# A change to a kernel

A Trainium2 kernel in raw Bass. Each change is traced through the code before it is run; then its result is given, and at the end why.

## The inputs

From the reference program:

~~~python
D_MODEL = 1024
BATCH = 1
SEQ = 256
DEPTH = 1
M_HEADS = 4
M_HEAD_DIM = 128
M_WIDTH = M_HEADS * M_HEAD_DIM
M_CONV = 4
M_CHUNK = 64
A_HEADS = 8
A_HEAD_DIM = 64
A_WIDTH = A_HEADS * A_HEAD_DIM
MOBA_BLOCK = 256
MOBA_TOPK = 3
Q_BLOCK = 64
ROPE_THETA = 10000.0
D_FF = ((8 * D_MODEL + 3 * 256 - 1) // (3 * 256)) * 256
N_MOD = 6
IN_SPLITS = (M_WIDTH, M_WIDTH, M_WIDTH, M_WIDTH, M_HEADS, M_HEADS, A_WIDTH, A_WIDTH, A_WIDTH, D_MODEL, D_MODEL)
D_IN = 4 * M_WIDTH + 2 * M_HEADS + 3 * A_WIDTH + 2 * D_MODEL
F_GATE_OFFSET = 4 * M_WIDTH + M_HEADS
RMS_EPS = 1e-6
POOL_WINDOWS = (2, 4, 8, 16)
N_POOL_GROUPS = len(POOL_WINDOWS)
POOL_GROUP_DIM = D_MODEL // 8
POOL_WIDTH = N_POOL_GROUPS * POOL_GROUP_DIM
SSD_WIDTH = D_MODEL
SSD_HEAD_DIM = 64
SSD_HEADS = SSD_WIDTH // SSD_HEAD_DIM
SSD_GROUPS = 2
HEADS_PER_GROUP = SSD_HEADS // SSD_GROUPS
SSD_STATE = 128
SSD_CONV = 4
SSD_CHUNK = 128
CONV_DIM = SSD_WIDTH + 2 * SSD_GROUPS * SSD_STATE
PEER_HEADS = 8
D_KEY = 256
def setup_inputs(seed=0):
    out = dict(first_inputs(seed))
    for name, value in second_inputs(seed + 1).items():
        if name != "x":
            out[name + "_2"] = value
    return out
def setup_inputs(seed=0):
    import zlib
    import numpy as np
    out = dict(_drawn_inputs(seed))
    spreads = {}
    factors = {'ada_b': 2.704,
     'norm1_g': 8.0,
     'norm2_g': 7.099,
     'conv_b': 64.0,
     'm_norm_g': 8.0,
     'norm_mix_2': 6.003,
     'norm_ffn_2': 22.064,
     'pool_b_2': 8.0,
     'pool_scale_2': 3.61,
     'conv_b_2': 21.836,
     'd_skip_2': 200.0,
     'ssd_norm_2': 36.118,
     'norm_final_2': 25.711}
    for name, (base, spread) in spreads.items():
        noise = np.random.default_rng([zlib.crc32(name.encode()), seed]).standard_normal(out[name].shape)
        drawn = base * np.exp(spread * noise) if base else spread * noise
        out[name] = jnp.asarray(drawn.astype(out[name].dtype))
    for name, factor in factors.items():
        out[name] = (out[name] * factor).astype(out[name].dtype)
    return out
~~~

## The kernel

This version passes the check below. Parts that the changes do not touch are left out, as marked.

~~~python
from contextlib import ExitStack, contextmanager
import concourse.bass as bass
from concourse import mybir
F32 = mybir.dt.float32
F32R = mybir.dt.float32r
I32 = mybir.dt.int32
U32 = mybir.dt.uint32
ALU = mybir.AluOpType
ACT = mybir.ActivationFunctionType
AX = mybir.AxisListType
P = 128
T = 256
NT = T // P
D = 1024
# ... lines 15 to 20 left out
SH, SP = 16, 64
# ... lines 22 to 39 left out
for _name, _width in (
    ("ada_b", 48), ("norm1", 8), ("norm2", 8), ("normf", 8), ("b_feat", Z_N), ("conv_w", 32), ("conv_b", 8),
    ("m_norm", 4), ("ada_b2", 48), ("norm_mix", 8), ("norm_ffn", 8), ("norm_final", 8), ("pool_b", 4),
# ... lines 43 to 47 left out
STREAM = (("gates", 1), ("tok", 16), ("feat", 28), ("proj", 8), ("wout", 8), ("gateup", 44), ("down", 22),
          ("dt", 1), ("win2", 24), ("wout2", 12), ("query", 16), ("expert_down", 128), ("expert_up", 128))
# ... lines 50 to 52 left out
RING_A = (("ssq1", 1), ("mixers", 48), ("ssq2", 1), ("gate", 22),
          ("ssqf", 1), ("ssq_mix", 1), ("win2", 20), ("ssd_decay", 20), ("ssq_ssd", 1), ("ssq_ffn", 1), ("query", 16),
          ("experts", 128), ("expert_up", 4), ("ssq_final", 1))
RING_D = (("gates", 1), ("tok", 8), ("gate_cols", 1), ("attn_scores", 8), ("m_decay", 4), ("m_scores", 4),
          ("m_out", 4), ("ymT", 4), ("proj", 16), ("wout", 8), ("up", 22), ("down", 4), ("dt", 1), ("dt_cols", 1),
# ... lines 58 to 62 left out
    for name, count in stages:
# ... lines 64 to 86 left out
def repeat(eng, times, per):
    before = {c: c.n for c in per}
    with eng.Fori(0, times) as i:
        for c, k in per.items():
            c.loop = i * k
        yield i
    for c, k in per.items():
        assert c.n - before[c] == k, (c.n - before[c], k)
        c.loop, c.n = None, before[c] + k * times
class Own:
    def __init__(self, eng, sem):
        self.eng, self.sem, self.count = eng, sem, Count()
# ... lines 99 to 104 left out
        self.pe, self.psum, self.ready, self.drained, self.count = pe, psum, ready, drained, Count()
# ... lines 106 to 116 left out
        self.eng, self.psum, self.ready, self.drained, self.count = eng, psum, ready, drained, Count()
# ... lines 118 to 126 left out
def two_mixers_program(nc, x, c, c_2, pos, cols_in, bias_tok, pool_w, keys, ada, ada2, gates, tok, feat, proj,
                       wout, gateup, down, dt, win2, wout2, query, expert_down, expert_up, out):
    with ExitStack() as ctx:
# ... lines 130 to 212 left out
        after = ADA_SLOTS * D + 2 * D
# ... lines 214 to 245 left out
        r_i, r_f, r_abs, r_e, r_u, r_t, r_l, r_s = [row(i) for i in range(8)]
        small = part(late, 2048, 256)
        m_cols = part(small, 0, 2, MH, NT)
        mx = part(small, 16, 16)
        nmx = part(small, 32, 16)
        sums = part(small, 48, 16)
        rsums = part(small, 64, 16)
        m_stat = part(small, 80, 5, NT * MH)
        s_cols = part(small, 128, 2, NT, SH)
        a_col = part(small, 192, 2)
        posf = part(small, 200, 2)
        rinv = sb("rinv", [P, T])
        rms = sb("rms", [P, T])
        pos_i = sb("pos_i", [P, NT], I32)
        scores = part(arena, 28672, NT, 2 * QH, NK)
        eq = part(arena, 28672, TOPK, NT * QH, TOPK)
        iota_k = rms[:, P:2 * P]
        top_v = part(late, 0, NT * QH, TOPK)
        pick_a = part(late, 256, NT * QH, TOPK)
        pick_b = part(late, 512, NT * QH, TOPK)
        idx = part(late, 768, NT * QH, 2, TOPK)
        picked = part(late, 1280, 3, NT * QH * TOPK)
        picksT = part(late, 0, 3, T)
        late_act = part(late, 768, 4, T)
        work = part(spare, 0, NT, 2, NK)
        work2 = part(spare, 512, NT, NK)
        i16 = part(spare, 768, NT, 3, TOPK).bitcast(U32)
        v16 = part(spare, 864, NT, 2, TOPK)
        cand = part(spare, 1024, NT, TOPK, TOPK)
        cand2 = part(spare, 1536, NT, TOPK * TOPK)
        pick_ab = part(rinv, 0, NT * QH, TOPK).bitcast(U32)
        pick_u = part(mask_st, 0, NT * QH, TOPK).bitcast(U32)
        ONEHOTS = 4
        hot = part(spare, 0, ONEHOTS, 2, NK)
        def col(name, j=0, n=1, parts=P):
            a, w = COLS[name]
            assert j + n <= w
            return cols[0:parts, a + j:a + j + n]
        def sel(h, heads):
            return ident[0:heads, h:h + 1].broadcast_to([heads, P])
        raw_full = [sem(f"raw_full{s}") for s in range(SLOTS)]
        ada_full = [sem(f"ada_full{s}") for s in range(ADA_SLOTS)]
        hi_ready, lo_ready, half_used, ada_used = sem("hi_ready"), sem("lo_ready"), sem("half_used"), sem("ada_used")
        a_ready, a_drained = sem("a_ready"), sem("a_drained")
        d_ready, d_drained = sem("d_ready"), sem("d_drained")
        block = ctx.enter_context(nc.Block())
        @block.sync
        def _(sp):
            sp.dma_start(cols[:, :], cols_in[:, :]).then_inc(sem("cols_in"), 16)
            sp.dma_start(c_row[:, 0, :], c.broadcast_to([P, D])).then_inc(sem("c_in"), 16)
            units, adas = Count(), Count()
            def load(src):
                n = units.n
                units.n += 1
                if n >= SLOTS:
                    v = 2 * (n - SLOTS) + 2
                    sp.wait_ge(lo_ready, v if units.loop is None else units.loop * 2 + v)
                sp.dma_start(raw[:, n % SLOTS * 1024:(n % SLOTS + 1) * 1024], src).then_inc(raw_full[n % SLOTS], 16)
            def load_ada(src):
                n = adas.n
                adas.n += 1
                if n >= ADA_SLOTS:
                    sp.wait_ge(ada_used, adas.value(ADA_SLOTS))
                sp.dma_start(ada_ring[:, n % ADA_SLOTS, :], src).then_inc(ada_full[n % ADA_SLOTS], 16)
            def stream(src, n, beside=None):
                turns, rest = divmod(n, 4)
                with repeat(sp, turns, {units: 4, adas: 4} if beside else {units: 4}) as i:
                    for j in range(4):
                        load(src(i * 4 + j))
                        if beside:
                            load_ada(beside(i * 4 + j))
                for j in range(turns * 4, n):
                    load(src(j))
            for j in range(ADA_SLOTS):
                load_ada(ada[j])
            sp.dma_start(xT[:, :, :], x[:, :, :]).then_inc(sem("x_in"), 16)
            load(gates[0])
# ... lines 323 to 357 stand in the diff
            sp.dma_start(out[:, :, :], mT[:, :, :]).then_inc(sem("out_stored"), 16)
            sp.wait_ge(sem("out_stored"), 16)
        @block.gpsimd
        def _(pool):
            own = Own(pool, sem("pool_own"))
            own(nc.gpsimd.memset(ident[:, :], 0.0))
            own(nc.gpsimd.affine_select(out=ident[:, :], in_=ident[:, :], compare_op=ALU.not_equal, fill=1.0,
                                        base=0, pattern=[[-1, P]], channel_multiplier=1))
            own(nc.gpsimd.memset(mask_ts[:, :], 0.0))
            own(nc.gpsimd.memset(mask_st[:, :], 0.0))
            own(nc.gpsimd.affine_select(out=mask_ts[:, P:T], in_=mask_ts[:, P:T], compare_op=ALU.is_ge, fill=FAR,
                                        base=0, pattern=[[-1, P]], channel_multiplier=1))
            own(nc.gpsimd.affine_select(out=mask_st[:, 0:P], in_=mask_st[:, 0:P], compare_op=ALU.is_ge, fill=FAR,
                                        base=0, pattern=[[1, P]], channel_multiplier=-1))
            nc.gpsimd.memset(ones[:, :], 1.0).then_inc(sem("consts"), 1)
            halves = Count()
            with repeat(pool, UNITS // 4, {halves: 8}):
                for _ in range(8):
                    n = halves.n
                    halves.n += 1
                    pool.wait_ge(hi_ready, halves.value())
                    s = n % SLOTS
                    nc.gpsimd.tensor_tensor(w_lo[:, s * HALF:(s + 1) * HALF], raw[:, n % 8 * HALF:(n % 8 + 1) * HALF],
                                            w_hi[:, s * HALF:(s + 1) * HALF].bitcast(F32),
                                            ALU.subtract).then_inc(lo_ready, 1)
        @block.scalar
        def _(act):
            A = Empty(act, psA, a_ready, a_drained)
            own = Own(act, sem("act_own"))
            def silu_c(k):
                act.wait_ge(sem("c_in"), 16 * (k + 1))
                nc.scalar.activation(c_row[:, k, :], c_row[:, k, :], ACT.Silu).then_inc(sem("c_act"), 1)
            silu_c(0)
            halves = Count()
            def next_stage():
                next_stage.n += 1
            next_stage.n = 0
            def split_half():
                n = halves.n
                halves.n += 1
                if n >= SLOTS:
                    act.wait_ge(half_used, halves.value(SLOTS) + next_stage.n)
                if n % 2 == 0:
                    at = 16 * (n // 8 + 1)
                    act.wait_ge(raw_full[n // 2 % SLOTS], at if halves.loop is None else halves.loop * 2 + at)
                nc.scalar.copy(w_hi[:, n % SLOTS * HALF:(n % SLOTS + 1) * HALF],
                               raw[:, n % 8 * HALF:(n % 8 + 1) * HALF]).then_inc(hi_ready, 1)
            def split(n_units=1):
                for _ in range(2 * n_units):
                    split_half()
            def root(src, sq, width, ready):
                for k in range(KC // 2):
                    act.wait_ge(*ready(k))
                    nc.scalar.activation(sq[:, 2 * k:2 * k + 2, :], src[:, 2 * k:2 * k + 2, :],
                                         ACT.Square).then_inc(sem("sq_ready"), 1)
                b = A.bank()
                A.free(nc.scalar.activation(rms[:, :], b[:, 0:T], ACT.Sqrt, bias=eps[:, 0:1], scale=1.0 / width))
            def norm_modulated(sq, shifts, ready):
                root(xT[:, :, :], sq, D, ready)
                for j in range(KC):
                    norm_modulated.n += 1
                    act.wait_ge(sem("xn_ready"), norm_modulated.n)
                    nc.scalar.activation(h_hi[:, j, :], sq[:, j, :], ACT.Identity, bias=shifts[:, j:j + 1],
                                         scale=1.0).then_inc(sem("h_hi"), 1)
            norm_modulated.n = 0
            split(1)
            act.wait_ge(sem("eps_set"), 1)
            norm_modulated(xn, mods[:, 0, 0:KC], lambda k: (sem("x_in"), 16))
            def log1p_exp(k):
                n = MH if k == 0 else SH
                act.wait_ge(sem("row_abs"), k + 1)
                nc.scalar.activation(r_e[0:n, :], r_abs[0:n, :], ACT.Exp, scale=-1.0).then_inc(sem("row_exp"), 1)
                if k == 0:
                    split(1)
                act.wait_ge(sem("row_u"), k + 1)
                nc.scalar.activation(r_l[0:n, :], r_u[0:n, :], ACT.Ln).then_inc(sem("row_ln"), 1)
            split(2)
# ... lines 435 to 443 left out
            with repeat(act, 3, {halves: 8}):
                split(4)
            next_stage()
            with repeat(act, 2, {A.count: 4, halves: 8}) as i:
# ... lines 448 to 519 left out
            norm_modulated(xn, mods[:, 0, 3 * KC:4 * KC], lambda k: (d_drained, D_AT["wout"] + 2 * k + 2))
# ... lines 521 to 530 left out
            with repeat(act, 5, {A.count: 4, halves: 16}) as i:
# ... lines 532 to 536 left out
            with repeat(act, 5, {halves: 8}):
                split(4)
            split(2)
            root(xT[:, :, :], xn2, D, lambda k: (d_drained, D_AT["down"] + k + 1))
# ... lines 541 to 546 left out
            with repeat(act, XBC // 4, {A.count: 4, halves: 8}) as i:
# ... lines 548 to 597 left out
            with repeat(act, EARLY // 4, {A.count: 4, halves: 8}) as i:
# ... lines 599 to 601 left out
            with repeat(act, 2, {A.count: 4, halves: 8}) as i:
# ... lines 603 to 606 left out
            with repeat(act, (P - LATE - EARLY) // 4 - 2, {A.count: 4, halves: 8}) as i:
# ... lines 608 to 620 left out
            with repeat(act, LATE // 4 - 1, {A.count: 4, halves: 8, late_n: 4}):
# ... lines 622 to 633 left out
            with repeat(act, (P - 4) // 4, {halves: 8}) as i:
# ... lines 635 to 641 left out
        def _(dve):
# ... lines 643 to 649 left out
            ada_n = Count()
            def ada_block(which, j):
                n = ada_n.n
                ada_n.n += 1
                s = n % ADA_SLOTS
                at = 16 * (n // ADA_SLOTS + 1)
                dve.wait_ge(ada_full[s], at if ada_n.loop is None else ada_n.loop * 4 + at)
                V.scalar_tensor_tensor(out=ada_ring[:, s, :], in0=ada_ring[:, s, :], scalar=1.0,
                                       in1=c_row[:, which, :], op0=ALU.mult, op1=ALU.mult,
                                       accum_out=mods[:, which, bass.ds(j, 1)]).then_inc(ada_used, 1)
            def ada_bias(which, lo, hi, bias, blocks):
                dve.wait_ge(ada_used, blocks)
                own(V.tensor_tensor(mods[:, which, lo * KC:hi * KC], mods[:, which, lo * KC:hi * KC],
                                    col(bias, lo * KC, (hi - lo) * KC), ALU.add))
# ... lines 664 to 691 left out
            with repeat(dve, 3, {ada_n: 4}) as i:
                for j in range(4):
                    ada_block(0, i * 4 + j)
            inverse_root("ssq1")
            for j in range(12, 16):
                ada_block(0, j)
            ada_bias(0, 0, 2, "ada_b", 16)
# ... lines 699 to 726 left out
            dve.wait_ge(sem("pos_in"), 16)
            own(V.tensor_copy(posf, pos_i[:, :]))
            for t in range(NT):
                own(V.tensor_scalar(trig[:, 2, t, :], col("inv_freq", 0, 32), posf[:, t:t + 1], None, ALU.mult))
            ang = trig[:, 2, :, :]
            for k, quarter in ((0, 0.25), (1, 0.0)):
                r = trig[:, k, :, :]
                own(V.tensor_scalar(trig[:, 3, :, :], ang, 1.0 / 6.283185307179586, quarter, ALU.mult, ALU.add))
                own(V.tensor_scalar(trig[:, 3, :, :], trig[:, 3, :, :], MAGIC, -MAGIC, ALU.add, ALU.add))
                for n, piece in enumerate(TWO_PI):
                    own(V.scalar_tensor_tensor(out=r, in0=trig[:, 3, :, :], scalar=-piece, in1=ang if n == 0 else r,
                                               op0=ALU.mult, op1=ALU.add))
                if quarter:
                    own(V.tensor_scalar(r, r, 1.5707963267948966, None, ALU.add))
                last = V.tensor_scalar(r, r, PI_BELOW, -PI_BELOW, ALU.min, ALU.max)
                if k == 0:
                    own(last)
            last.then_inc(sem("angles"), 1)
            dve.wait_ge(sem("b_tok_in"), 16)
            def other_mods(first):
                for j in range(first, first + 4):
                    ada_block(0, j)
            for b in range(2):
                for t in range(NT):
                    Dr.free(V.tensor_tensor(toks[:, t, b * 512:(b + 1) * 512], Dr.bank(), b_tok[:, b, :], ALU.add),
                            settle=True)
                other_mods(16 + 4 * b)
            dve.wait_ge(sem("trig"), 1)
            for t in range(NT):
                halves = toks[:, t, 0:1024].rearrange("p (h z d) -> p z h d", z=2, d=32)
                cos = trig[:, 0, t, :].unsqueeze(1).broadcast_to([P, 16, 32])
                sin = trig[:, 1, t, :].unsqueeze(1).broadcast_to([P, 16, 32])
                for z in range(2):
                    V.tensor_tensor(turn[:, 0, z, :, :], halves[:, z, :, :], cos, ALU.mult)
                    own(V.tensor_tensor(turn[:, 1, z, :, :], halves[:, z, :, :], sin, ALU.mult))
                V.tensor_tensor(halves[:, 0, :, :], turn[:, 0, 0, :, :], turn[:, 1, 1, :, :],
                                ALU.subtract).then_inc(sem("roped"), 1)
                V.tensor_tensor(halves[:, 1, :, :], turn[:, 0, 1, :, :], turn[:, 1, 0, :, :],
                                ALU.add).then_inc(sem("roped"), 1)
                dve.wait_ge(sem("roped"), 2 * t + 2)
            for t in range(NT):
                Dr.free(V.tensor_tensor(v_tok[:, t, :], Dr.bank(), b_tok[:, 2, :], ALU.add))
            other_mods(24)
            for t in range(NT):
                Dr.free(V.tensor_tensor(v_ext[:, t, :, 0:MD], Dr.bank().rearrange("p (h d) -> p h d", h=MH),
                                        b_tok[:, 3, :].rearrange("p (h d) -> p h d", h=MH), ALU.add))
            def convs(j, src, dst, weights, ready, first):
                w = COLS[weights][0]
                for back in range(CONV):
                    for k in range(4):
                        tap = cols[:, bass.ds(j * CONV + (w + k * CONV + CONV - 1 - back), 1)]
                        if back == 0:
                            dve.wait_ge(a_drained, j + (first + k + 1))
                            ins = V.tensor_scalar(dst[:, j + k, :], src[:, j + k, :], tap, None, ALU.mult)
                        else:
                            dve.wait_ge(own.sem, own.count.value(3 if back < CONV - 1 else 3 - k))
                            ins = V.scalar_tensor_tensor(out=dst[:, j + k, back:T], in0=src[:, j + k, 0:T - back],
                                                         scalar=tap, in1=dst[:, j + k, back:T],
                                                         op0=ALU.mult, op1=ALU.add)
                        if back < CONV - 1:
                            ins.then_inc(own.sem, 1)
                            own.count.n += 1
                        else:
                            ins.then_inc(ready, 1)
            with repeat(dve, 2 * MH // 4, {own.count: 4 * (CONV - 1), ada_n: 4}) as i:
                for k in range(4):
                    ada_block(0, i * 4 + (k + 28))
                convs(i * 4, zT, convT, "conv_w", sem("conv_ready"), A_AT["mixers"])
            b = Dr.bank()
            Dr.free(V.tensor_copy(m_cols.rearrange("p k h t -> p k t h"),
                                  b[:, 0:16].rearrange("p (k t h) -> p k t h", k=2, t=NT)), settle=True)
            dve.sem_inc(sem("m_cols"), 1)
            dve.wait_ge(sem("c_act"), 2)
            for h in range(AH):
                b = Dr.bank()
                own(V.tensor_tensor_reduce(probs[:, h, 0:P], b[:, 0:P], mask_ts[:, P:T], 1.0, LOWEST,
                                           ALU.add, ALU.max, mx[:, 2 * h:2 * h + 1]))
# ... lines 804 to 810 stand in the diff
            for h in range(MH):
                b = Dr.bank()
# ... lines 813 to 819 stand in the diff
                for t in range(NT):
                    p = probs[:, h, 0:P] if t == 0 else probs[:, h, P:3 * P]
                    k = h * NT + t
                    V.tensor_scalar(p, p, rsums[:, k:k + 1], None, ALU.mult).then_inc(sem("probs"), 1)
            for h in range(MH):
# ... lines 825 to 835 stand in the diff
            own(V.tensor_tensor(m_stat[:, 0, :], m_stat[:, 0, :], m_cols[:, 1, :, :].rearrange("p h t -> p (h t)"),
                                ALU.max))
            own(V.reciprocal(m_stat[:, 1, :], m_stat[:, 0, :]))
            own(V.tensor_tensor(nd[:, :, 0:MD], nd[:, :, 0:MD],
                                m_stat[:, 1, :].unsqueeze(2).broadcast_to([P, NT * MH, MD]), ALU.mult))
            for k in range(NT * MH):
                own(V.tensor_tensor_reduce(xn[:, 0, 0:MD], nd[:, k, 0:MD], nd[:, k, 0:MD], 1.0, 0.0,
                                           ALU.mult, ALU.add, m_stat[:, 2, k:k + 1]))
            dve.sem_inc(sem("m_ms"), 1)
            dve.wait_ge(sem("m_rms"), 1)
            own(V.reciprocal(m_stat[:, 4, :], m_stat[:, 3, :]))
            V.tensor_tensor(nd[:, :, 0:MD], nd[:, :, 0:MD],
                            m_stat[:, 4, :].unsqueeze(2).broadcast_to([P, NT * MH, MD]),
                            ALU.mult).then_inc(sem("m_normed"), 1)
            dve.wait_ge(sem("sig_ready"), 1)
            for h in range(MH):
                Dr.free(V.scalar_tensor_tensor(out=ymT[:, h, :], in0=Dr.bank()[:, 0:T], scalar=col("m_norm", h),
                                               in1=zT[:, Z_MO + h, :], op0=ALU.mult, op1=ALU.mult))
            dve.wait_ge(d_drained, D_AT["ymT"] + MH)
            for n, j in enumerate((4, 5, 6, 7, 0, 1, 2, 3)):
                dve.wait_ge(sem("y_hi"), n + 1)
                lower(y_lo[:, j, :], ymT[:, j, :] if j < MH else yaT[:, j - MH, :], y_hi[:, j, :], "y_lo")
            def lower_m(j):
                dve.wait_ge(sem("m_hi"), j + 1)
                lower(h_lo[:, j, :], mT[:, j, :], h_hi[:, j, :], "m_lo")
            dve.wait_ge(sem("sig_ready"), 4)
            for j in range(KC):
# ... lines 863 to 869 stand in the diff
            lower_m(KC - 1)
            ada_bias(0, 2, 3, "ada_b", 24)
            def residual(j, bank, gate_col):
                return V.scalar_tensor_tensor(out=xT[:, j, :], in0=bank, scalar=gate_col[:, j:j + 1],
                                              in1=xT[:, j, :], op0=ALU.mult, op1=ALU.add)
            def residual_all(gate_col):
                for k in range(BANKS):
                    b = Dr.bank()
# ... lines 878 to 887 stand in the diff
            def f_lower(j):
                dve.wait_ge(sem("f_hi"), j + 1)
                lower(f_lo[:, j, :], fT[:, j, :], f_hi[:, j, :], "f_lo")
            def up_chunk(j, behind=True):
                b = Dr.bank()
                dve.wait_ge(a_drained, j + (A_AT["gate"] + 1))
                Dr.free(V.tensor_tensor(fT[:, j, :], b[:, 0:T], fT[:, j, :], ALU.mult))
                if behind:
# ... lines 896 to 909 stand in the diff
            dve.wait_ge(sem("x_normed"), KC)
            gains(1, 0, 1, "norm_mix")
            norm_modulated("ssq_mix", xn2, scale_cols[:, 0, :], mods[:, 1, 0:KC])
            gains(1, 1, 4, "norm_ffn")
            S = slice(0, SH)
            own(V.memset(r_s[S, :], 0.0))
            Dr.free(V.tensor_scalar(r_f[S, :], Dr.bank()[S, 0:T], col("dt_bias", parts=SH), None, ALU.add),
                    settle=True)
            log1p_exp(1, SH)
            own(V.scalar_tensor_tensor(out=r_i[S, :], in0=r_f[S, :], scalar=0.0, in1=r_l[S, :],
                                       op0=ALU.max, op1=ALU.add))
            dve.wait_ge(sem("a_exp"), 1)
            own(V.tensor_scalar(r_t[S, :], r_i[S, :], a_col[S, 0:1], -1.0, ALU.mult, ALU.mult))
            V.tensor_tensor_scan(r_u[S, :], r_t[S, :], r_s[S, :], 0.0, ALU.add, ALU.add).then_inc(sem("dt_rows"), 1)
            with repeat(dve, XBC // 4, {own.count: 4 * (CONV - 1)}) as i:
                convs(i * 4, z2T, xbcT, "conv_w2", sem("conv2_ready"), A_AT["win2"])
            own(V.memset(inv_t[:, 0, :], 1.0))
            own(V.tensor_tensor_scan(inv_t[:, 1, :], inv_t[:, 0, :], inv_t[:, 0, :], 0.0, ALU.add, ALU.max))
            own(V.memset(pool_a[:, :, 0:16], 0.0))
            own(V.memset(pool_b[:, :, 0:16], 0.0))
            own(V.reciprocal(inv_t[:, 0, :], inv_t[:, 1, :]))
            b = Dr.bank()
            V.tensor_scalar(s_cols[:, 0, :, :].rearrange("p t h -> p (t h)"), b[:, 0:2 * SH], -1.0, None, ALU.mult)
            Dr.free(V.tensor_copy(s_cols[:, 1, :, :].rearrange("p t h -> p (t h)"), b[:, 2 * SH:4 * SH]), settle=True)
            for j in range(4):
                t, side = divmod(j, 2)
                Dr.free(V.tensor_copy(xs_tok[:, t, side * 512:(side + 1) * 512], Dr.bank()))
            for g in range(SG):
                Dr.free(V.tensor_copy(cbT[:, g, :], Dr.bank()[:, 0:3 * P]), settle=True)
            def ssd_weights(h):
                g = h // (SH // SG)
                dve.wait_ge(a_drained, decay_bank(h) + 1)
                for s, (a, e) in enumerate(((0, T), (T, 3 * P))):
                    w = ssd_w[:, h % 4, a:e]
                    V.scalar_tensor_tensor(out=w, in0=w, scalar=s_cols[:, 1, s, h:h + 1], in1=cbT[:, g, a:e],
                                           op0=ALU.mult, op1=ALU.mult).then_inc(sem("ssd_w"), 1)
            def ssd_out(j):
                Dr.free(V.scalar_tensor_tensor(out=mixT[:, NPOOL + j, :], in0=xbcT[:, j, :], scalar=col("d_skip", j),
                                               in1=Dr.bank()[:, 0:T], op0=ALU.mult, op1=ALU.add), settle=True)
                V.tensor_tensor(mixT[:, NPOOL + j, :], mixT[:, NPOOL + j, :], z2T[:, Z2_Z + j, :],
                                ALU.mult).then_inc(sem("ssd_y"), 1)
            bufs = [pool_a, pool_b]
            def pool_sums(g):
                if g == 0:
                    dve.wait_ge(a_drained, pool_bank(NPOOL - 1) + 1)
                    own(V.tensor_copy(pool_a[:, :, 16:PADDED], z2T[:, Z2_POOL:Z2_POOL + NPOOL, :]))
                w = POOLS[g] // 2
                a, b = bufs[g % 2], bufs[(g + 1) % 2]
                own(V.tensor_tensor(b[:, g:NPOOL, 16:PADDED], a[:, g:NPOOL, 16:PADDED],
                                    a[:, g:NPOOL, 16 - w:PADDED - w], ALU.add))
            def pool_means():
                wins = [bufs[(g + 1) % 2][:, g, 16:PADDED] for g in range(NPOOL)]
                for g, win in enumerate(wins):
                    own(V.scalar_tensor_tensor(out=win, in0=inv_t[:, 0, :], scalar=1.0 / POOLS[g], in1=win,
                                               op0=ALU.max, op1=ALU.mult))
                    V.tensor_tensor(win, win, z2T[:, Z2_POOL + g, :], ALU.subtract).then_inc(sem("pooled"), 1)
            dve.wait_ge(sem("xbc"), XBC)
            for j in range(KC):
                ssd_weights(2 * j)
                ssd_weights(2 * j + 1)
                if j >= 1:
                    ssd_out(j - 1)
                if j >= KC - NPOOL:
                    pool_sums(j - (KC - NPOOL))
            ssd_out(KC - 1)
            pool_means()
            for g in range(NPOOL):
                Dr.free(V.tensor_scalar(mixT[:, g, :], Dr.bank()[:, 0:T], col("pool_b", g), col("pool_scale", g),
                                        ALU.add, ALU.mult))
            def lower_mix(j):
                dve.wait_ge(sem("mix_hi"), j + 1)
                lower(mix_lo[:, j, :], mixT[:, j, :], mix_hi[:, j, :], "mix_lo")
            for j in range(NPOOL):
                lower_mix(j)
            inverse_root("ssq_ssd")
            for j in range(KC + 1):
                if j < KC:
                    y = mixT[:, NPOOL + j, :]
                    V.scalar_tensor_tensor(out=y, in0=y, scalar=col("ssd_norm", j), in1=rinv[:, :], op0=ALU.mult,
                                           op1=ALU.mult).then_inc(sem("ssd_normed"), 1)
                if j >= 1:
                    lower_mix(NPOOL + j - 1)
            residual_all(mods[:, 1, 2 * KC:3 * KC])
            norm_modulated("ssq_ffn", xn2, scale_cols[:, 1, :], mods[:, 1, 3 * KC:4 * KC])
# ... lines 994 to 999 stand in the diff
                    dve.wait_ge(own.sem, own.count.value(1))
                    dve.sem_inc(sem("top_steps"), 1)
                    fn(t).then_inc(own.sem, 1)
                    own.count.n += 1
            def top16(vals, ids, src, spare):
                step(lambda t: V.max(vals(t)[:, 0:8], src(t)))
                step(lambda t: V.max_index(ids(t)[:, 0:8], vals(t)[:, 0:8], src(t)))
                step(lambda t: V.match_replace(spare(t), vals(t)[:, 0:8], src(t), LOWEST))
                step(lambda t: V.max(vals(t)[:, 8:16], spare(t)))
                step(lambda t: V.max_index(ids(t)[:, 8:16], vals(t)[:, 8:16], spare(t)))
            flat = scores.rearrange("p t j n -> p (t j) n")
            with repeat(dve, QH, {own.count: NT * 20}) as h:
                step(lambda t: V.tensor_copy(work[:, t, :, :], flat[:, bass.ds(h * 2 + t * 2 * QH, 2), :]))
                for z in range(2):
                    top16(lambda t: v16[:, t, z, :], lambda t: i16[:, t, z, :], lambda t: work[:, t, z, :],
                          lambda t: work2[:, t, :])
                step(lambda t: V.tensor_copy(idx[:, h + t * QH, :, :], i16[:, t, 0:2, :]))
                step(lambda t: V.tensor_tensor(cand[:, t, :, :],
                                               v16[:, t, 0, :].unsqueeze(2).broadcast_to([P, TOPK, TOPK]),
                                               v16[:, t, 1, :].unsqueeze(1).broadcast_to([P, TOPK, TOPK]), ALU.add))
                top16(lambda t: v16[:, t, 0, :], lambda t: i16[:, t, 2, :],
                      lambda t: cand[:, t, :, :].rearrange("p a b -> p (a b)"), lambda t: cand2[:, t, :])
                step(lambda t: V.tensor_copy(top_v[:, h + t * QH, :], v16[:, t, 0, :]))
                step(lambda t: V.tensor_copy(pick_ab[:, h + t * QH, :], i16[:, t, 2, :]))
            dve.wait_ge(own.sem, own.count.value())
            own(V.tensor_scalar(pick_u, pick_ab, 4, None, ALU.logical_shift_right))
            own(V.tensor_copy(pick_a, pick_u))
            own(V.tensor_scalar(pick_u, pick_ab, 15, None, ALU.bitwise_and))
            own(V.tensor_copy(pick_b, pick_u))
            for z, pick in ((0, pick_a), (1, pick_b)):
                for i in range(TOPK):
                    last = V.scalar_tensor_tensor(out=eq[:, i, :, :], in0=pick, scalar=float(i),
                                                  in1=idx[:, :, z, i:i + 1].broadcast_to([P, NT * QH, TOPK]),
                                                  op0=ALU.is_equal, op1=ALU.mult)
                own(last)
                own(V.tensor_reduce(picked[:, z, :], eq.rearrange("p i a k -> p (a k) i"), AX.X, ALU.add))
            gates = picked[:, 2, :].rearrange("p (a k) -> p a k", k=TOPK)
            V.tensor_tensor(gates, top_v, top_v[:, :, 0:1].broadcast_to([P, NT * QH, TOPK]),
                            ALU.subtract).then_inc(sem("gate_args"), 1)
            own(V.memset(U[:, P - LATE + EARLY:P, :], 1.0))
            dve.wait_ge(sem("gate_exp"), 1)
            own(V.tensor_reduce(mx, gates, AX.X, ALU.add))
            own(V.reciprocal(rsums, mx))
            V.tensor_tensor(gates, gates, rsums.unsqueeze(2).broadcast_to([P, NT * QH, TOPK]),
                            ALU.mult).then_inc(sem("picked"), 1)
            for z in range(3):
                Dr.free(V.tensor_copy(picksT[:, z, :], Dr.bank()[:, 0:T]), settle=True)
            hots = Count()
            def one_hots(t):
                n = hots.n
                hots.n += 1
                if n >= ONEHOTS:
                    dve.wait_ge(d_ready, hots.value(ONEHOTS) + D_AT["spread"])
                h = hot[:, n % ONEHOTS, :, :]
                V.tensor_scalar(h[:, 0, :], iota_k, picksT[:, 0, bass.ds(t, 1)], None,
                                ALU.is_equal).then_inc(sem("one_hots"), 1)
                V.tensor_scalar(h[:, 1, :], iota_k, picksT[:, 1, bass.ds(t, 1)], picksT[:, 2, bass.ds(t, 1)],
                                ALU.is_equal, ALU.mult).then_inc(sem("one_hots"), 1)
            def gate_experts(t):
                u = U[:, :, bass.ds(t, 1)].rearrange("p e t -> p (e t)")
                Dr.free(V.tensor_tensor(u, Dr.bank()[:, 0:P], u, ALU.mult))
            late_n = Count()
            def multiply_late(j):
                n = late_n.n
                late_n.n += 1
                dve.wait_ge(a_drained, late_n.value() + (A_AT["experts"] + P - LATE))
                dve.wait_ge(d_drained, Dr.count.value())
                V.tensor_tensor(U[:, j, :], late_act[:, n % 4, :], U[:, j, :], ALU.mult).then_inc(sem("late_used"), 1)
                dve.wait_ge(sem("late_used"), late_n.value())
            for t in range(4):
                one_hots(t)
            dve.wait_ge(a_drained, A_AT["experts"] + P - LATE)
            def four_tokens(t, late):
                for k in range(4):
                    one_hots(t + (k + 4))
                    if k == 3 and late is not None:
# ... lines 1076 to 1080 left out
            with repeat(dve, LATE // 4 - 2, {hots: 16, Dr.count: 16, late_n: 4}) as i:
# ... lines 1082 to 1093 left out
            with repeat(dve, P // 4, {late_n: 0}) as i:
# ... lines 1095 to 1105 left out
        def _(pe):
# ... lines 1107 to 1152 left out
            def columns(R, n, rhs, second=None, ends=True, ready=None):
# ... lines 1154 to 1164 left out
                if turns:
                    with repeat(pe, turns, counts):
# ... lines 1167 to 1180 left out
            def row_blocks(n, rhs, ready):
# ... lines 1182 to 1187 left out
                with repeat(pe, turns, {halves: 8}) as i:
# ... lines 1189 to 1290 left out
            with repeat(pe, 2, {halves: 8, Dr.count: 8}):
# ... lines 1292 to 1366 left out
            def key_scores(j):
                pe.wait_ge(a_drained, A_AT["query"] + j + 1)
# ... lines 1369 to 1399 left out
            with repeat(pe, LATE // 4, {halves: 8, A.count: 4, Dr.count: 16, one_hot: 16}):
# ... lines 1401 to 1410 left out
            with repeat(pe, P // 4 - 2, {halves: 8}) as i:
# ... lines 1412 to 1416 left out
def kernel(**inputs):
# ... lines 1418 to 1429 left out
        for src, to in at:
# ... lines 1431 to 1435 left out
    tok = np.stack([w_in[:, s] for s in tok_cols])
    tok = np.ascontiguousarray(tok.reshape(4, 4, 2, P, 512).transpose(0, 1, 3, 2, 4)).reshape(16, P, D)
# ... lines 1438 to 1441 left out
    down = a["expert_down_2"][0].reshape(P, P, KC, P)
    down = np.ascontiguousarray(down.transpose(1, 3, 2, 0)).reshape(P, P, D)
    keys = np.stack([a["sub_keys1_2"][0], a["sub_keys2_2"][0]], axis=1)
    half = np.arange(32, dtype=f32) / f32(32)
    per_part = {
        "ada_b": chunks(a["ada_b"][0]), "norm1": chunks(a["norm1_g"][0]), "norm2": chunks(a["norm2_g"][0]),
        "normf": chunks(a["normf_g"]), "b_feat": chunks(np.concatenate([b_in[s] for s in feat_cols])),
        "conv_w": a["conv_w"][0].reshape(CONV, 8, P).transpose(2, 1, 0).reshape(P, 32),
        "conv_b": chunks(a["conv_b"][0]), "m_norm": chunks(a["m_norm_g"][0]), "ada_b2": chunks(a["b_ada_2"][0]),
# ... lines 1451 to 1453 left out
        "conv_b2": chunks(a["conv_b_2"][0]), "d_skip": chunks(np.repeat(a["d_skip_2"][0], SP)),
# ... lines 1455 to 1461 left out
    arrays = {
# ... lines 1463 to 1471 left out
        "ada": np.ascontiguousarray(a["ada_w"][0].T).reshape(48, P, D),
        "ada2": np.ascontiguousarray(a["w_ada_2"][0].T).reshape(48, P, D),
        "tok": tok,
        "feat": columns(np.concatenate([w_in[:, s] for s in feat_cols], axis=1)),
        "proj": columns(np.concatenate([a["p_mlstm"][0], a["p_moba"][0]], axis=0)),
        "wout": columns(a["w_out"][0]),
        "gateup": columns(gate_up),
        "down": a["w_down"][0].reshape(FC, P, D),
        "win2": columns(win2),
        "wout2": a["w_out_2"][0].reshape(MIXC, P, D),
        "query": columns(a["w_query_2"][0]),
        "expert_down": down,
# ... lines 1484 to 1493 left out
~~~

## The check

Each version is built for the chip and then run in the instruction-level simulator with its race detector on. The run must end, and the outputs must be finite and agree with the reference within bounds. A version can fail by a data race, a semaphore race, a deadlock, NaN or inf, wrong values, a read of memory that it has not written, or a refusal by the build. The simulator fills memory that was never written with NaN and refuses most reads of bytes that still belong to an earlier tile.

## Change 1, to the kernel above

~~~diff
--- before.py
+++ after.py
@@ -323,35 +323,42 @@
             with repeat(sp, 3, {adas: 4}) as i:
                 for j in range(4):
                     load_ada(ada[i * 4 + (j + 4)])
-            for j in range(3):
+            for j in range(4):
                 load(tok[j])
             sp.dma_start(pos_i[:, :], pos[:, :]).then_inc(sem("pos_in"), 16)
             sp.dma_start(b_tok, bias_tok.rearrange("a b -> () (a b)").broadcast_to([P, 2048]).rearrange(
                 "p (a b) -> p a b", a=TOK_BLOCKS)).then_inc(sem("b_tok_in"), 16)
             sp.dma_start(c_row[:, 1, :], c_2.broadcast_to([P, D])).then_inc(sem("c_in"), 16)
-            load(tok[3])
             stream(lambda u: tok[u + 4], 12, lambda u: ada[u + 16])
             stream(lambda u: feat[u], 8, lambda u: ada[u + 28])
-            stream(lambda u: feat[u + 8], 4)
-            stream(lambda u: feat[u + 12], 16, lambda u: ada2[u])
-            stream(lambda u: proj[u], 8, lambda u: ada[u + 36])
-            stream(lambda u: wout[u], 4, lambda u: ada[u + 44])
-            stream(lambda u: wout[u + 4], 4)
+            stream(lambda u: feat[u + 8], 4, lambda u: ada[u + 36])
+            stream(lambda u: feat[u + 12], 16)
+            stream(lambda u: proj[u], 8)
+            stream(lambda u: wout[u], 8)
             stream(lambda u: gateup[u], 4)
-            with repeat(sp, 5, {units: 8, adas: 4}) as i:
+            with repeat(sp, 5, {units: 8, adas: 6}) as i:
                 for j in range(8):
                     load(gateup[i * 8 + (j + 4)])
                     if j % 2 == 1:
-                        load_ada(ada2[i * 4 + (j // 2 + 16)])
-            stream(lambda u: down[u], 12, lambda u: ada2[u + 36])
-            stream(lambda u: down[u + 12], 10)
+                        load_ada(ada2[i * 4 + j // 2])
+                    if j % 4 == 3:
+                        load_ada(ada2[i * 2 + (j // 4 + 20)])
+            stream(lambda u: down[u], 8, lambda u: ada[u + 40])
+            stream(lambda u: down[u + 8], 8, lambda u: ada2[u + 30])
+            for j in range(6):
+                load(down[16 + j])
+                if j < 2:
+                    load_ada(ada2[38 + j])
             load(dt[0])
             stream(lambda u: win2[u], 24)
             sp.wait_ge(d_drained, D_AT["down"] + 4)
             sp.dma_start(pool_wt, pool_w[:, :, :]).then_inc(sem("pool_w_in"), 16)
             sp.dma_start(keysT, keys[:, :, :]).then_inc(sem("keys_in"), 16)
             stream(lambda u: wout2[u], 12)
-            stream(lambda u: query[u], 16)
+            for u in range(16):
+                load(query[u])
+                if u % 2 == 1:
+                    load_ada(ada2[u // 2 + 40])
             stream(lambda u: expert_down[u], 128)
             stream(lambda u: expert_up[:, u, :], 128)
             sp.wait_ge(sem("y_ready"), KC)
@@ -804,7 +811,7 @@
                 Dr.free(V.tensor_tensor_reduce(probs[:, h, P:3 * P], b[:, P:3 * P], mask_ts[:, :], 1.0, LOWEST,
                                                ALU.add, ALU.max, mx[:, 2 * h + 1:2 * h + 2]), settle=True)
                 if h % 2 == 1:
-                    ada_block(1, h // 2)
+                    ada_block(0, h // 2 + 36)
                 if h % 4 == 3:
                     V.tensor_scalar(nmx[:, 2 * h - 6:2 * h + 2], mx[:, 2 * h - 6:2 * h + 2], -(AD ** -0.5), None,
                                     ALU.mult).then_inc(sem("nmx"), 1)
@@ -813,7 +820,6 @@
                 V.tensor_tensor(mw[:, h, T:3 * P], b[:, P:T], mask_st[:, 0:P], ALU.add)
                 Dr.free(V.tensor_tensor(mw[:, h, 0:T], b[:, 0:T], mask_st[:, :], ALU.add), settle=True)
                 dve.sem_inc(sem("m_args"), 1)
-                ada_block(1, h + 4)
             dve.wait_ge(sem("exps"), AH * NT)
             own(V.reciprocal(rsums, sums))
             for h in range(AH):
@@ -825,11 +831,9 @@
                 dve.wait_ge(sem("m_w"), 2 * h + 2)
                 Dr.free(V.scalar_tensor_tensor(out=mw[:, h, :], in0=Dr.bank()[:, 0:3 * P], scalar=MD ** -0.5,
                                                in1=mw[:, h, :], op0=ALU.mult, op1=ALU.mult))
-                ada_block(1, h + 8)
             for h in range(MH):
                 Dr.free(V.tensor_copy(nd[:, 2 * h:2 * h + 2, :],
                                       Dr.bank()[:, 0:2 * (MD + 1)].rearrange("p (t d) -> p t d", t=NT)), settle=True)
-                ada_block(1, h + 12)
             den = nd[:, :, MD:MD + 1].rearrange("p a b -> p (a b)")
             own(V.scalar_tensor_tensor(out=m_stat[:, 0, :], in0=den, scalar=-1.0, in1=den,
                                        op0=ALU.mult, op1=ALU.max))
@@ -863,7 +867,6 @@
                 Dr.free(V.tensor_tensor(mT[:, j, :], Dr.bank()[:, 0:T], zT[:, Z_GA + j, :], ALU.mult))
                 Dr.free(V.tensor_tensor(xn[:, j, :], Dr.bank()[:, 0:T], zT[:, Z_GB + j, :], ALU.mult), settle=True)
                 V.tensor_tensor(mT[:, j, :], mT[:, j, :], xn[:, j, :], ALU.add).then_inc(sem("merged"), 1)
-                ada_block(0, j + 36)
                 if j >= 2:
                     lower_m(j - 2)
             lower_m(KC - 2)
@@ -878,10 +881,8 @@
                     residual(2 * k, b[:, 0:T], gate_col)
                     Dr.free(residual(2 * k + 1, b[:, T:2 * T], gate_col), settle=True)
             for j in range(KC):
-                if j < 4:
-                    ada_block(0, j + 44)
                 if j == 4:
-                    ada_bias(0, 3, 6, "ada_b", 64)
+                    ada_bias(0, 3, 5, "ada_b", 40)
                     gains(0, 1, 4, "norm2")
                 Dr.free(residual(j, Dr.bank()[:, 0:T], mods[:, 0, 2 * KC:3 * KC]), settle=True)
             norm_modulated("ssq2", xn, scale_cols[:, 1, :], mods[:, 0, 3 * KC:4 * KC])
@@ -896,14 +897,19 @@
                     f_lower(j - 1)
             up_chunk(0, False)
             up_chunk(1)
-            with repeat(dve, 5, {Dr.count: 4, ada_n: 4}) as i:
+            with repeat(dve, 5, {Dr.count: 4, ada_n: 6}) as i:
                 for j in range(4):
-                    ada_block(1, i * 4 + (j + 16))
+                    ada_block(1, i * 4 + j)
+                    if j % 2 == 1:
+                        ada_block(1, i * 2 + (j // 2 + 20))
                     up_chunk(i * 4 + (j + 2))
             f_lower(FC - 1)
-            for j in range(36, 48):
+            for j in range(40, 48):
+                ada_block(0, j)
+            for j in range(30, 40):
                 ada_block(1, j)
-            ada_bias(1, 0, 6, "ada_b2", 96)
+            ada_bias(0, 5, 6, "ada_b", 78)
+            ada_bias(1, 0, 5, "ada_b2", 88)
             residual_all(mods[:, 0, 5 * KC:6 * KC])
             inverse_root("ssqf")
             scaled(xT, xT, col("normf", 0, KC), "x_normed")
@@ -994,6 +1000,9 @@
             for j in range(2 * QH):
                 Dr.free(V.tensor_copy(scores[:, :, j, :], Dr.bank()[:, 0:NT * NK].rearrange("p (t n) -> p t n", t=NT)),
                         settle=j == 2 * QH - 1)
+                if j % 2 == 0:
+                    ada_block(1, j // 2 + 40)
+            ada_bias(1, 5, 6, "ada_b2", 96)
             own(V.tensor_tensor_scan(iota_k, ones[:, :], mask_ts[:, 0:P], -1.0, ALU.add, ALU.max))
             def step(fn):
                 for t in range(NT):
~~~

### Trace

**Step 1. Hunks in order.**
- SP, early: `tok[3]` joins the loop ahead of the `pos_i`, `b_tok` and `c_row[:, 1, :]` DMAs (`raw`, `raw_full`).
- SP, streams: ada 36..39 now ride with feat 8..11. The feat 12.., proj and wout streams lose their ada partners.
- SP, gateup: `repeat(sp, 5, {units: 8, adas: 6})`, with six `load_ada` per trip (`ada_ring`, `ada_full`, `ada_used`).
- SP, down: ada 40..47, then ada2 30..37, then 38 and 39. The query stream is unrolled with ada2 40..47.
- DVE, score loop: `ada_block(1, h // 2)` becomes `ada_block(0, h // 2 + 36)`.
- DVE: three blocks under `h + 4`, `h + 8` and `h + 12` are removed, as are `j + 36` in the merge and `j + 44` in the residual.
- DVE: `ada_bias(0, 3, 5, "ada_b", 40)`.
- DVE, gate loop: `{Dr.count: 4, ada_n: 6}`, six blocks per trip. Then ada 40..47, ada2 30..39, and two bias adds at 78 and 88.
- DVE, key scores: eight blocks, 40..47 of ada2, then a bias add at 96.

**Step 2. Does moving `tok[3]` upset the raw ring?** The unit order is still gates[0], tok[0..3], and so on. Each load waits only on `lo_ready` for a unit `SLOTS` earlier. Moving it ahead of three DMAs adds a dependence only if `lo_ready` needs one of those DMAs. The printed Act code does `split(1)` after waits on nothing but raw loads and `eps_set`, `x_in` and norm work. The first DVE wait on `pos_in` follows that norm work. Lines 435-443 and the PE body are left out, so nothing further is claimed about this wait.

**Step 3. Do the load and use orders agree before gateup?** SP loads ada 0..3, then 4..15, 16..27 beside tok, 28..35 beside feat and 36..39 beside feat 8..11, for a total of 40. DVE uses 12 in its loop, then 12..15, `other_mods(16)`, `(20)` and `(24)`, eight from 28, and h = 1, 3, 5, 7 giving 36..39, also a total of 40. The orders match. The bias over chunks 3 and 4 covers rows 24..39 and waits for 40, which is exactly enough.

**Step 4. How many slots has the ring?** The opening is `for j in range(ADA_SLOTS): load_ada(ada[j])`, followed by `ada[i * 4 + (j + 4)]`. With the DVE consuming 0..15 in order, `ADA_SLOTS` must be 4. The factor in `ada_n.loop * 4 + at` agrees: 16 / 4 = 4 counts per load. The constant is not in the diff.

**Step 5. Do the six loads per trip agree with that ring?** SP order per trip:
- j=1: 4i
- j=3: 4i+1, then 2i+20
- j=5: 4i+2
- j=7: 4i+3, then 2i+21

DVE order per trip is 4i; 4i+1, 2i+20; 4i+2; 4i+3, 2i+21. The row order matches.

The slot is a different matter. `load_ada` uses `n % ADA_SLOTS` with `n = adas.n`, a Python integer. `repeat` traces the body once and sets only `c.loop = i * k`. The body has n = 40..45, so its slots are 0, 1, 2, 3, 0, 1 on every trip. A continuing rotation would need trip 1 to start at slot 2, since 46 % 4 = 2. All former loops had k = 4, for which fixed slots are right.

**Step 6. What protects slot 0 at the trip boundary?** Trip 0 puts load 44 into slot 0. Trip 1's first load, 46, also goes to slot 0. Its guard is `sp.wait_ge(ada_used, adas.value(ADA_SLOTS))`. `Count.value` is left out, but its uses fix it as running total minus argument. With 47 loads counted, the guard asks for 43, meaning blocks 0..42 are used. Block 44, the last occupant of slot 0, is not among them.

Could another wait order it? Between loads 44 and 46 SP also issues load 45 and two gateup units, whose waits are on `lo_ready` from Pool. Pool's halves follow Act's splits. In the printed lines neither waits on `ada_used` or on `ada_full[0]`. An indirect chain would have to pass through Act's gate loop, waiting on a PE bank that the DVE drained. Unit 13's `lo_ready` guard concerns unit 9 of gateup, whose product feeds `up_chunk(4)`. Block 44 comes after `up_chunk(4)` in the DVE stream, since trip 0 has j=3 there and `up_chunk(i * 4 + (j + 2))` ran with j=2. Splitting that unit needs buffer space, not the result of a later chunk. No printed line closes it.

**Step 7. What are the colliding accesses?** DMA 46 writes `ada_ring[:, 0, :]`. DMA 44 writes those same bytes, and the DVE's block 44 reads them as `in0` and writes them back as `out`. The Trainium skill's DMA page says two DMAs on one queue are not ordered in completion and that only a waited completion semaphore orders them. SP never waits for load 44. The pair DMA 44 / DMA 46 is therefore unordered, and so is DVE 44 / DMA 46. Both DMAs also raise `ada_full[0]` while in flight together, so the DVE's wait for 192 could be filled by increments from either. That is a semaphore ambiguity of the same origin.

**Step 8. What happens in later trips if execution goes on?** The DVE wait is `loop * 4 + at`, with loop = 6i, so it grows by 24 per trip.
- Slot 0, trip 1: 176 + 24 = 200, and load 46 brings the count to 208. Met.
- Slot 2, trip 0, n = 42: at = 176, with 11 loads giving 176. Met.
- Slot 2, trip 1: the wait is 200, but 12 loads give 192. The next load into slot 2 is ordinal 54 in trip 2, guarded by `ada_used >= 51`.

The DVE has then issued blocks 0..47 only, so `ada_used` stays at 48. SP cannot reach load 54 and the DVE cannot pass block 48. This is a hang on every schedule, but it comes later than load 46.

**Step 9. Remaining places.** After the loop both sides count 70. SP then adds 8 + 8 + 2 = 18 for 88, and DVE adds 8 + 10 = 88. The thresholds 78, 88 and 96 suit those totals. The query phase has eight loads and eight blocks in the same order. `c_row[:, 1, :]` is still protected by `dve.wait_ge(sem("c_act"), 2)`. These counts hold, but the loop before them stops progress.

**Step 10. Weighing.** The row order and thresholds are sound. The fault is a ring of four fed by a loop body of six with slots fixed at trace time. First met is the unordered rewrite of slot 0 by trip 1's first ada load against load 44 and the DVE's block 44. The order is missing whatever the timing, so a detector should report it as a data race. The semaphore ambiguity on `ada_full[0]` arises at the same place. The certain hang at the DVE's slot 2 wait follows in the same trip and is the main alternative. The forecast is a data race.

Verdict before the run: it fails with a data race (chance of passing: 2 in 100).

### Result

The version failed with a data race.

~~~text
RaceCondition: Single-core race (core 0)
WRITE(arena_57) without proper synchronization with prior op WRITE(arena_57) that updates ada_full0 to 192, but this WRITE only waited on ada_full0 >= 176. Both are SDMA packets (numbered per (queue, engine) ring, over the whole run, in the order their producers registered them): prior is packets on HWDGE queue of SP (qSPDynamicHW) engines 0,1,2,3,4,5,6,7,8,9,10,11,12,13,14,15 (#123 on engine 0); current is packets on HWDGE queue of SP (qSPDynamicHW) engines 0,1,2,3,4,5,6,7,8,9,10,11,12,13,14,15 (#127 on engine 0): same ring (engine 0), but no packet from #123 up to (not including) #127 carrie [cut]
Prior Instruction I-637 :  SP DMACopy out=[dt.float32@arena_57_set:[[32768, 128], [1, 1024]], R64[SP_bcreg0_lo:SP_bcreg0_hi]] in=[dt.float32@ada2_set:R[SP_tmp_635][[1024, 128], [1, 1024]], R64[SP_bcreg0_lo:SP_bcreg0_hi]] queue=qSPDynamicHW mode=Copy oob_is_err=True cce_op=AluOpType.bypass single_packet=False ant_dge_precooked=True  update:S[ada_full0]+=16
Current Instruction I-535 :  SP DMACopy out=[dt.float32@arena_57_set:[[32768, 128], [1, 1024]], R64[SP_bcreg0_lo:SP_bcreg0_hi]] in=[dt.float32@ada2_set:R[SP_tmp_533][[1024, 128], [1, 1024]], R64[SP_bcreg0_lo:SP_bcreg0_hi]] queue=qSPDynamicHW mode=Copy oob_is_err=True cce_op=AluOpType.bypass single_packet=False ant_dge_precooked=True  update:S[ada_full0]+=16
~~~

## Trying a fix

Steps 5 to 7 found this. Load 44, the twelfth into slot 0, is the prior write raising `ada_full0` to 192; load 46 of the next trip is the current write, ordered only behind 176. The message is cut at its packet remark. Each `repeat` body needs a multiple of four ada loads.

~~~diff
--- before.py
+++ after.py
@@ -337,17 +337,15 @@
             stream(lambda u: wout[u], 8)
             stream(lambda u: gateup[u], 4)
-            with repeat(sp, 5, {units: 8, adas: 6}) as i:
+            with repeat(sp, 5, {units: 8, adas: 4}) as i:
                 for j in range(8):
                     load(gateup[i * 8 + (j + 4)])
                     if j % 2 == 1:
                         load_ada(ada2[i * 4 + j // 2])
-                    if j % 4 == 3:
-                        load_ada(ada2[i * 2 + (j // 4 + 20)])
             stream(lambda u: down[u], 8, lambda u: ada[u + 40])
-            stream(lambda u: down[u + 8], 8, lambda u: ada2[u + 30])
+            stream(lambda u: down[u + 8], 8, lambda u: ada2[u + 20])
             for j in range(6):
                 load(down[16 + j])
-                if j < 2:
-                    load_ada(ada2[38 + j])
+                for k in range(2):
+                    load_ada(ada2[j * 2 + k + 28])
             load(dt[0])
             stream(lambda u: win2[u], 24)
@@ -898,16 +896,14 @@
             up_chunk(0, False)
             up_chunk(1)
-            with repeat(dve, 5, {Dr.count: 4, ada_n: 6}) as i:
+            with repeat(dve, 5, {Dr.count: 4, ada_n: 4}) as i:
                 for j in range(4):
                     ada_block(1, i * 4 + j)
-                    if j % 2 == 1:
-                        ada_block(1, i * 2 + (j // 2 + 20))
                     up_chunk(i * 4 + (j + 2))
             f_lower(FC - 1)
             for j in range(40, 48):
                 ada_block(0, j)
-            for j in range(30, 40):
+            for j in range(20, 40):
                 ada_block(1, j)
-            ada_bias(0, 5, 6, "ada_b", 78)
+            ada_bias(0, 5, 6, "ada_b", 68)
             ada_bias(1, 0, 5, "ada_b2", 88)
             residual_all(mods[:, 0, 5 * KC:6 * KC])
~~~

Four ada loads per trip return to the same slots with guards and waits rising by 16 per slot, which closes the race and the hang. Counts run 40, 60, 68, 88 and 96 on both sides. The moved rows follow the same order. The main risk is a fault hidden until now: the ring is live in the query phase, where left-out lines may place other tensors on its bytes. Chance of passing: 50 in 100.

The patched version passed the check.

The pass confirms that four ada loads per trip cure the race, with the totals 40, 60, 68, 88 and 96 agreeing; the patched version was not run on a chip. The feared reuse of the ring's bytes, a guess at left-out lines, did not show. In "guards and waits rising by 16 per slot", the guards on `ada_used` rise by 4 per trip. Given up: ada2 20..29 leave the gate loop. No printed place needs the same mend.

## Why change 1 failed

`repeat` traces its body once and only sets `c.loop = i * k`, while `load_ada` and `ada_block` pick the slot from the Python count. A body whose ring entries are not a multiple of the slots therefore restarts at the wrong slot. Before the change every body that used the ada ring had four entries, so each guard covered the slot's previous block.

The rule comes from the code's ring arithmetic. The Trainium skill's DMA page adds that DMAs of one queue may finish writing out of order. A chip is exposed to the same overwrite, and by the code's counts would hang in trip 1 (not run).

The trace in hindsight. The forecast was right, for the right cause. Steps 5 and 6 decided it: fixed slots under a body of six, and a guard that leaves out block 44.

Step 7 is false in "SP never waits for load 44": load 48's guard is 49 - 4 = 45, which covers block 44. The wait is missing before load 46.

Step 8's hang recounts correctly. It was not reached in the run, and the patched version lacks it: its waits rise by 16 per trip, which is what four loads per trip deliver.

Step 6's dismissal of an indirect order through the gateup units leaned on left-out PE and Act lines; the message settles it. Step 2's list of the waits before Act's `split(1)` leaves out the wait of `silu_c(0)` on `c_in`; its DMA is issued before every load, so nothing changes. Step 2's doubt about moving `tok[3]` is answered by the patched version, which keeps that move and passed.

To carry over. When a change alters how many ring entries a `repeat` body uses, check that the count per trip is a multiple of the slot number, because slots picked from the Python count stay fixed while the guards move on by the loop term.
